# A change to a kernel

A Trainium2 kernel in raw Bass. Each change is traced through the code before it is run; then its result is given, and at the end why.

## The inputs

From the reference program:

~~~python
D_MODEL = 1024
BATCH = 1
SEQ = 256
DEPTH = 1
CHUNK = 64
N_ATTN_HEADS = 8
HEAD_DIM = 64
ATTN_WIDTH = N_ATTN_HEADS * HEAD_DIM
CONV_GROUPS = 8
CONV_WIDTH_CH = 512
CONV_K = 3
Q_BLOCK = 128
FFN_HIDDEN = int(math.ceil(8 * D_MODEL / 3 / 256) * 256)
RMS_EPS = 1e-6
_COLS = [ATTN_WIDTH, ATTN_WIDTH, ATTN_WIDTH, N_ATTN_HEADS,
         CONV_WIDTH_CH, CONV_WIDTH_CH, CONV_WIDTH_CH,
         D_MODEL, D_MODEL]
IN_COLS = sum(_COLS)
_SPLITS = list(np.cumsum(_COLS)[:-1])
DEPTH_2 = 2
N_MIXERS = 2
N_HEADS = 8
HEAD_DIM_2 = D_MODEL // N_HEADS
DIFF_HALF = HEAD_DIM_2 // 2
MOBA_BLOCK = 256
MOBA_TOPK = 3
D_FF = -(-8 * D_MODEL // (3 * 256)) * 256
N_BUCKETS = 32
MAX_EXACT = N_BUCKETS // 2
MAX_DISTANCE = 2048
N_MOBA_LAYERS = (DEPTH_2 + 1) // 2
N_DIFF_LAYERS = DEPTH_2 // 2
NEG_INF = -1e30
_drawn_inputs = setup_inputs
def setup_inputs(seed=0):
    out = dict(first_inputs(seed))
    for name, value in second_inputs(seed + 1).items():
        if name != "x":
            out[name + "_2"] = value
    return out
def setup_inputs(seed=0):
    import zlib
    import numpy as np
    out = dict(_drawn_inputs(seed))
    spreads = {}
    factors = {'ada_b_2': 3.645}
    for name, (base, spread) in spreads.items():
        noise = np.random.default_rng([zlib.crc32(name.encode()), seed]).standard_normal(out[name].shape)
        drawn = base * np.exp(spread * noise) if base else spread * noise
        out[name] = __import__('jax').numpy.asarray(drawn.astype(out[name].dtype))
    for name, factor in factors.items():
        out[name] = (out[name] * factor).astype(out[name].dtype)
    return out
~~~

## The kernel

This version passes the check below. Parts that the changes do not touch are left out, as marked.

~~~python
import math
from contextlib import ExitStack
from functools import partial
import concourse.bass as bass
from concourse import mybir
F32 = mybir.dt.float32
F32R = mybir.dt.float32r
ALU = mybir.AluOpType
ACT = mybir.ActivationFunctionType
AX_X = mybir.AxisListType.X
P = 128
S = 256
NT = S // P
D = 1024
KC = D // P
H = 8
HD1 = 64
AW = H * HD1
AC = AW // P
HD2 = D // H
DIFF = HD2 // 2
FF = -(-8 * D // (3 * 256)) * 256
FG = FF // 256
BUCKETS = 32
EPS = 1e-6
NEG = -1e30
LAMBDA_INIT = 0.8 - 0.6 * math.exp(-0.3 * 1)
SLAB = 2048
N_RAW, N_HI, N_LO = 6, 4, 4
AHEAD = 3
COLUMNS = {}
# ... lines 32 to 34 left out
N_COLUMNS = sum(w for _, w in COLUMNS.values())
IDENT, ONES, FLIP, TRI = 0, P, 2 * P, 3 * P
MASK = TRI + NT * S
N_CONST = MASK + S
BIAS_W = 3 * P
class Mark:
    def __init__(self, sem, value):
        self.sem, self.value = sem, value
class Counter:
    def __init__(self, sem):
        self.sem, self.count = sem, 0
    def step(self, n):
        self.count += n
        return Mark(self.sem, self.count)
class Queue:
    def __init__(self, counter):
        self.counter, self.items, self.seen = counter, [], {}
    def wait(self, *marks):
        for m in marks:
            if m is not None and self.seen.get(id(m.sem), 0) < m.value:
                self.seen[id(m.sem)] = m.value
                self.items.append((None, m.sem, m.value))
    def do(self, issue):
        self.items.append((issue, None, 0))
    def step(self, issue):
        m = self.counter.step(1)
        self.items.append((issue, m.sem, 1))
        return m
    def dma(self, issue, counter):
        m = counter.step(16)
        self.items.append((issue, m.sem, 16))
        return m
    def play(self, engine):
        for issue, sem, n in self.items:
            if issue is None:
                engine.wait_ge(sem, n)
            elif sem is None:
                issue()
            else:
                issue().then_inc(sem, n)
def slab_order():
    def ffn(gate_up, down, base):
        order = []
        for g in range(FG):
            order += [(gate_up, base * 2 * FG + g), (gate_up, base * 2 * FG + FG + g)]
            if g:
                order.append((down, base * FG + g - 1))
        return order + [(down, base * FG + FG - 1)]
# ... lines 83 to 86 left out
    order += [("mix", 6 + i) for i in range(8)]
    order += [("branch", i) for i in range(4)] + [("out1", i) for i in (0, 2, 1, 3)]
    order += ffn("gate_up1", "down1", 0)
    for i, name in enumerate(("moba", "diff")):
        for j in range(4):
            order += [(name + "_qk", j), (name + "_qk", 4 + j)]
        order += [(name + "_v", j) for j in range(4)]
        order += [(name + "_o", j) for j in (0, 2, 1, 3)]
        order += ffn("gate_up2", "down2", i)
    return order
def build_program(nc, dram, out):
    with ExitStack() as ctx:
        def sb(name, shape, dt=F32):
            return ctx.enter_context(nc.sbuf_tensor(name, shape, dt))
        def sem(name):
            return ctx.enter_context(nc.semaphore(name))
        raw = [sb(f"raw{i}", [P, SLAB]) for i in range(N_RAW)]
        high = [sb(f"high{i}", [P, SLAB], F32R) for i in range(N_HI)]
        low = [sb(f"low{i}", [P, SLAB], F32R) for i in range(N_LO)]
        x_res = sb("x_res", [P, NT, D])
        h_hi = sb("h_hi", [P, KC, S], F32R)
        h_lo = sb("h_lo", [P, KC, S], F32R)
        y_hi = sb("y_hi", [P, KC, S], F32R)
        y_lo = sb("y_lo", [P, KC, S], F32R)
        work = sb("work", [P, 2 * NT * D])
        work_a = work[:, 0:NT * D]
        work_b = work[:, NT * D:].rearrange("p (k n) -> p k n", k=KC)
        work_v = sb("work_v", [P, NT, D])
        bias = sb("bias", [P, H, S])
        work_b_flat = work[:, NT * D:]
        gain = [sb(f"gain{i}", [P, D]) for i in range(3)]
        ada = sb("ada", [P, SLAB])
        prob = [sb(f"prob{i}", [P, 3 * P]) for i in range(4)]
        prob_t = [sb(f"prob_t{i}", [P, 3 * P]) for i in range(2)]
        const = sb("const", [P, N_CONST])
        cols = sb("cols", [P, N_COLUMNS])
        c_act = sb("c_act", [P, KC])
        mod_cols = sb("mod_cols", [P, 8, KC])
        stat = sb("stat", [P, 32])
        soft = sb("soft", [P, 4, 8])
        lam_sb = sb("lam_sb", [P, 4])
        lam_pr = sb("lam_pr", [P, 2 * DIFF])
        subln_sc = sb("subln_sc", [P, 1])
        wf_raw = sb("wf_raw", [P, KC * H])
        wf_hi = sb("wf_hi", [P, KC * H], F32R)
# ... lines 132 to 135 left out
        psum = [ctx.enter_context(nc.psum_tensor(f"psum{i}", [P, 512], F32)) for i in range(8)]
        bias_dram = nc.dram_tensor("bias_dram", (H, BIAS_W), F32, kind="Internal").ap()
        pe = Queue(Counter(sem("pe_done")))
        act = Queue(Counter(sem("act_done")))
# ... lines 140 to 151 left out
        ident = const[:, IDENT:IDENT + P]
# ... lines 153 to 155 left out
        mask = const[:, MASK:MASK + S]
        def col(name, a=0, n=None):
            o, w = COLUMNS[name]
            return cols[:, o + a:o + a + (w if n is None else n)]
        x_loaded = [sync.dma(partial(nc.sync.dma_start, x_res[:, t, :], dram["x"][t * P:(t + 1) * P, :]), x_in[t]) for t in range(NT)]
        cols_loaded = act.dma(partial(nc.scalar.dma_start, cols[:, :], dram["cols"]), cols_in)
        ident_loaded = act.dma(partial(nc.scalar.dma_start, ident, dram["const"][:, IDENT:IDENT + P]), ident_in)
        bank_free = [[] for _ in range(8)]
        turn = [0]
        def take_bank():
            i = turn[0] % 4
            turn[0] += 1
            pe.wait(*bank_free[i])
            bank_free[i] = []
            return i
# ... lines 171 to 177 left out
        for b, (lo, hi, _) in enumerate(ada_plan):
# ... lines 179 to 187 left out
        def load_next():
            i = loads[0]
            if i >= len(stream):
                return
            loads[0] += 1
            kind, n = stream[i]
            src = dram["ada"][n] if kind == "ada" else dram[main[n][0]][main[n][1]]
            slot = i % N_RAW
            sync.wait(raw_free[slot])
            raw_loaded[i] = sync.dma(partial(nc.sync.dma_start, raw[slot][:, :], src), raw_in[slot])
# ... lines 198 to 202 left out
        def split_slab(i, n, s):
            src, hi, lo = raw[i % N_RAW][:, s], high[n % N_HI][:, s], low[n % N_LO][:, s]
            act.wait(raw_loaded[i], slab_used.get(n - N_HI))
            rounded = act.step(partial(nc.scalar.activation, hi, src, ACT.Copy))
            dve.wait(rounded, slab_used.get(n - N_LO))
            rest = dve.step(partial(nc.vector.tensor_tensor, lo, src, hi.bitcast(F32), ALU.subtract))
            return (rounded, rest), rest
# ... lines 210 to 238 left out
        def next_slab(name, index, ahead=AHEAD):
            n = used[0]
            used[0] += 1
            assert main[n] == (name, index), (main[n], name, index)
            while (n + ahead not in slab_split) and done_items[0] < len(stream):
                split_next()
            pe.wait(*slab_split[n])
            return n, high[n % N_HI], low[n % N_LO]
        def slab_done(n, mark):
            slab_used[n] = mark
            while pending:
                pending.pop(0)()
        def weights_still(name, index, hi, lo, ready, kcs, n_chunks):
            n, wh, wl = next_slab(name, index)
            wh = wh[:, :].rearrange("p (k n) -> p k n", k=kcs)
            wl = wl[:, :].rearrange("p (k n) -> p k n", k=kcs)
            banks = []
            for j0 in range(0, n_chunks, 2):
                banks.append(take_bank())
                for k in range(kcs):
                    pe.wait(*ready(k))
                    for j in (j0, j0 + 1):
                        o = psum[banks[-1]][:, (j - j0) * S:(j - j0 + 1) * S]
                        a, b = wh[:, k, j * P:(j + 1) * P], wl[:, k, j * P:(j + 1) * P]
                        first, last = k == 0 and j == j0, k == kcs - 1
                        pe.do(partial(nc.tensor.matmul, o, a, hi(k), start=first, stop=False))
                        pe.do(partial(nc.tensor.matmul, o, a, lo(k), start=False, stop=False))
                        issue = partial(nc.tensor.matmul, o, b, hi(k), start=False, stop=last and j > j0)
                        mark = pe.step(issue) if last and j > j0 else pe.do(issue)
            slab_done(n, mark)
            return banks, mark
        def weights_moving(name, parts, hi, lo, ready, kcs, k_all):
            slabs = []
            for i, (index, k0, blocks) in enumerate(parts):
                n, wh, wl = next_slab(name, index, AHEAD - i)
                slabs.append((n, k0, blocks, *(w[:, :].rearrange("p (k n) -> p k n", k=kcs) for w in (wh, wl))))
            marks = {}
            for t in range(NT):
                for c in sorted({c for _, _, blocks, _, _ in slabs for c in blocks}):
                    o = psum[4 + 2 * t + c][:, :]
                    for n, k0, blocks, wh, wl in slabs:
                        if c not in blocks:
                            continue
                        j = blocks.index(c)
                        for k in range(kcs):
                            if n == 0 and k == kcs // 2:
                                pe.wait(*second_half)
                            pe.wait(*ready(k0 + k))
                            a, b = hi(k0 + k, t), lo(k0 + k, t)
                            vh, vl = wh[:, k, j * 512:(j + 1) * 512], wl[:, k, j * 512:(j + 1) * 512]
                            first, last = k0 + k == 0, k0 + k == k_all - 1
                            if first:
                                pe.wait(*bank_free[4 + 2 * t + c])
                                bank_free[4 + 2 * t + c] = []
                            pe.do(partial(nc.tensor.matmul, o, a, vh, start=first, stop=False))
                            pe.do(partial(nc.tensor.matmul, o, a, vl, start=False, stop=False))
                            issue = partial(nc.tensor.matmul, o, b, vh, start=False, stop=last)
                            if k == kcs - 1:
                                marks[t, c] = pe.step(issue)
                            else:
                                pe.do(issue)
                        if t == NT - 1 and c == blocks[-1]:
                            slab_done(n, marks[t, c])
            return marks
        gain_ready = [None] * 3
        gain_used = [None] * 3
        def load_gain(slot, src):
            pool.wait(gain_used[slot])
            gain_used[slot] = None
            gain_ready[slot] = pool.dma(partial(nc.gpsimd.dma_start, gain[slot][:, :], src.partition_broadcast(P)), gain_in[slot])
        gain_slot = {(0, 0): 2, (0, 1): 0, (1, 0): 1, (1, 1): 2}
        mod_ready = {}
        def finish_ada(block, summed, halves=(0, 1)):
# ... lines 312 to 314 left out
            for half in halves:
                section = 2 * b + half
                part, what = divmod(section, 3)
                if what < 2:
                    i = take_bank()
                    for k in range(KC):
                        a = ada[:, half * D + k * P:half * D + (k + 1) * P]
                        issue = partial(nc.tensor.matmul, psum[i][:, k:k + 1], a, ones[:, 0:1], start=True, stop=True)
                        last = pe.step(issue) if k == KC - 1 else pe.do(issue)
                    dve.wait(last)
                    place = mod_cols[:, 4 * layer + 2 * part + (1 - what), :]
                    if what == 0:
                        got = dve.step(partial(nc.vector.tensor_copy, place, psum[i][:, 0:KC]))
                    else:
                        g = col(f"g{layer}{2 * part}")
                        got = dve.step(partial(nc.vector.scalar_tensor_tensor,
                            out=place, in0=psum[i][:, 0:KC], scalar=1.0, in1=g, op0=ALU.add, op1=ALU.mult))
                    bank_free[i] = [got]
                    mod_ready[layer, part, what] = got
                else:
                    slot = gain_slot[layer, part]
                    assert gain_used[slot] is None and gain_ready[slot] is not None
                    for c in range(2):
                        i = take_bank()
                        a = ada[:, half * D + c * 512:half * D + (c + 1) * 512]
                        last = pe.step(partial(nc.tensor.matmul, psum[i][:, :], ones, a, start=True, stop=True))
                        dve.wait(last, gain_ready[slot])
                        g = gain[slot][:, c * 512:(c + 1) * 512]
                        got = dve.step(partial(nc.vector.tensor_tensor, g, psum[i][:, :], g, ALU.mult))
                        bank_free[i] = [got]
                    gain_ready[slot] = got
            ada_state["free"] = last
        minus_half = sb("minus_half", [P, NT * H])
        halves_ready = pool.step(partial(nc.gpsimd.memset, minus_half[:, :], -0.5))
        def inverse_rms(sums, n, given):
            pool.wait(given, halves_ready)
            return pool.step(partial(nc.gpsimd.tensor_tensor, sums, sums, minus_half[:, 0:n], ALU.pow))
        h_used = [None]
        work_used = [None]
        def half_of(t, c):
            return slice((2 * t + c) * 512, (2 * t + c + 1) * 512)
        def square_half(src, ready, t, c, base):
            act.wait(ready)
            return act.step(partial(
                nc.scalar.activation, work_b_flat[:, half_of(t, c)], src, ACT.Square, scale=D ** -0.5,
                accum_out=stat[:, base + 2 * t + c:base + 2 * t + c + 1]))
        def join_halves(squares, t, base):
            a = stat[:, base + 2 * t:base + 2 * t + 1]
            dve.wait(*squares)
            m = dve.step(partial(nc.vector.scalar_tensor_tensor, out=a, in0=a, scalar=EPS,
                                 in1=stat[:, base + 2 * t + 1:base + 2 * t + 2], op0=ALU.add, op1=ALU.add))
            return a, inverse_rms(a, 1, m)
        def square_x(t, x_ready):
            return join_halves([square_half(x_res[:, t, c * 512:(c + 1) * 512], x_ready[c], t, c, 0) for c in range(2)], t, 0)
        def scale_x(t, r):
            dve.wait(r[1])
            return [dve.step(partial(nc.vector.tensor_scalar, work_a[:, half_of(t, c)], x_res[:, t, c * 512:(c + 1) * 512],
                                     r[0], None, ALU.mult)) for c in range(2)]
        def turn_normed(normed, scale, shift, given, between=None):
            pe.wait(ident_loaded)
            banks = [take_bank() for _ in range(KC // 2)]
            turned = [None] * KC
            for t in range(NT):
                for k in range(KC):
                    pe.wait(normed[t][k // (KC // 2)])
                    o = psum[banks[k // 2]][:, (k % 2) * S + t * P:(k % 2) * S + (t + 1) * P]
                    issue = partial(nc.tensor.transpose, o, work_a[:, t * D + k * P:t * D + (k + 1) * P], ident)
                    turned[k] = pe.step(issue) if t == NT - 1 and k % 2 else pe.do(issue)
            ready = []
            for b in range(KC // 2):
                act.wait(turned[2 * b + 1], *given)
                full = []
                for k in (2 * b, 2 * b + 1):
                    o = psum[banks[b]][:, (k % 2) * S:(k % 2 + 1) * S]
                    if shift is None:
                        full.append(act.step(partial(nc.scalar.activation, work_b[:, k, :], o, ACT.Copy, scale=scale[:, k:k + 1])))
                    else:
                        full.append(act.step(partial(nc.scalar.activation, work_b[:, k, :], o, ACT.Identity,
                                                     scale=scale[:, k:k + 1], bias=shift[:, k:k + 1])))
                bank_free[banks[b]] = [full[-1]]
                for s, m in [(slice(k, k + 1), full[k]) for k in range(2)] if b == 0 else [(slice(2 * b, 2 * b + 2), full[1])]:
                    dve.wait(m, h_used[0])
                    hi = dve.step(partial(nc.vector.tensor_copy, h_hi[:, s, :], work_b[:, s, :]))
                    dve.wait(hi)
                    lo = dve.step(partial(
                        nc.vector.tensor_tensor, h_lo[:, s, :], work_b[:, s, :], h_hi[:, s, :].bitcast(F32), ALU.subtract))
                    ready += [(hi, lo)] * (s.stop - s.start)
                if b == 0 and between:
                    between()
            work_used[0] = lo
            return lambda k: ready[k]
        def gain_product(t, c, slot, ready):
            dve.wait(ready)
            m = dve.step(partial(nc.vector.tensor_tensor, work_a[:, half_of(t, c)],
                                 psum[4 + 2 * t + c][:, :], gain[slot][:, c * 512:(c + 1) * 512], ALU.mult))
            bank_free[4 + 2 * t + c] = [ready, m]
            return m
        def post_norm(marks, slot, then=None):
            act.wait(work_used[0])
            dve.wait(work_used[0], gain_ready[slot])
            x_ready, normed, r_x = [], [], None
            for t in range(NT):
                squares = []
                for c in range(2):
                    squares.append(square_half(psum[4 + 2 * t + c][:, :], marks[t, c], t, c, 4))
                    if c == 0:
                        gained = gain_product(t, c, slot, squares[c])
                if r_x:
                    normed.append(scale_x(t - 1, r_x))
                a, r = join_halves(squares, t, 4)
                gained = gain_product(t, 1, slot, squares[1])
                dve.wait(r, gained)
                x_ready.append([dve.step(partial(
                    nc.vector.scalar_tensor_tensor, out=x_res[:, t, c * 512:(c + 1) * 512], in0=work_a[:, half_of(t, c)],
                    scalar=a, in1=x_res[:, t, c * 512:(c + 1) * 512], op0=ALU.mult, op1=ALU.add)) for c in range(2)])
                if t == NT - 1:
                    gain_used[slot] = gained
                    gain_ready[slot] = None
                    while at_norm:
                        at_norm.pop(0)()
                    at_norm.extend(at_next)
                    at_next.clear()
                if then:
                    r_x = square_x(t, x_ready[t])
            if not then:
                return x_ready
            normed.append(scale_x(NT - 1, r_x))
            return turn_normed(normed, *then())
        h_of = (lambda k: h_hi[:, k, :], lambda k: h_lo[:, k, :])
        h_tok = (lambda k, t: h_hi[:, k, t * P:(t + 1) * P], lambda k, t: h_lo[:, k, t * P:(t + 1) * P])
        y_tok = (lambda k, t: y_hi[:, k, t * P:(t + 1) * P], lambda k, t: y_lo[:, k, t * P:(t + 1) * P])
        y_used = [None]
        work_v_used = [None]
        def feed_forward(gate_up, down, base, ready, meanwhile={}):
            hidden_ready, hidden_used = {}, {}
            hidden = (lambda k, t: y_hi[:, k % 8, t * P:(t + 1) * P], lambda k, t: y_lo[:, k % 8, t * P:(t + 1) * P])
            def down_groups(*groups):
                m = weights_moving(down, [(base * FG + g, 2 * g, (0, 1)) for g in groups], *hidden,
                                   lambda k: hidden_ready[k // 2], 2, 2 * FG)
                for g in groups:
                    hidden_used[g] = m[NT - 1, 1]
                return m
            for g in range(FG):
                (gate,), gate_done = weights_still(gate_up, base * 2 * FG + g, *h_of, ready, KC, 2)
                s = slice(2 * (g % 4), 2 * (g % 4) + 2)
                tmp = work_v[:, g % 2, :].rearrange("p (a k n) -> p a k n", a=2, k=2)
                pair = lambda i: psum[i][:, :].rearrange("p (k n) -> p k n", k=2)
                act.wait(gate_done, work_v_used[0])
                silu = act.step(partial(nc.scalar.activation, tmp[:, 0], pair(gate), ACT.Silu))
                bank_free[gate] = [silu]
                (up,), up_done = weights_still(gate_up, base * 2 * FG + FG + g, *h_of, ready, KC, 2)
                dve.wait(silu, up_done)
                full = dve.step(partial(nc.vector.tensor_tensor, tmp[:, 1], pair(up), tmp[:, 0], ALU.mult))
                bank_free[up] = [full]
                act.wait(full, hidden_used.get(g - 4), y_used[0])
                hi = act.step(partial(nc.scalar.activation, y_hi[:, s, :], tmp[:, 1], ACT.Copy))
                dve.wait(hi, full)
                lo = dve.step(partial(nc.vector.tensor_tensor,
                    y_lo[:, s, :], tmp[:, 1], y_hi[:, s, :].bitcast(F32), ALU.subtract))
                hidden_ready[g] = (hi, lo)
                if 0 < g < FG - 1:
                    down_groups(g - 1)
                if g in meanwhile:
                    meanwhile[g]()
            h_used[0] = up_done
            m = down_groups(FG - 2, FG - 1)
            y_used[0] = m[NT - 1, 1]
            work_v_used[0] = lo
            return m
        prob_turn, prob_t_turn = [0], [0]
        prob_free, prob_t_free = [None] * 4, [None] * 2
        W0, W1 = slice(0, P), slice(P, 3 * P)
        def exp_sum(b, top):
            z, s = prob[b], soft[:, b, :]
            act.wait(top)
            for t, w in enumerate((W0, W1)):
                ex = act.step(partial(nc.scalar.activation, z[:, w], z[:, w], ACT.Exp, bias=s[:, t:t + 1],
                                      accum_out=s[:, 2 + t:3 + t]))
            dve.wait(ex)
            return dve.step(partial(nc.vector.reciprocal, s[:, 4:6], s[:, 2:4]))
        def next_prob(score_done):
            b = prob_turn[0] % 4
            prob_turn[0] += 1
            dve.wait(score_done, prob_free[b])
            return b
        def softmax_decayed(i, score_done, h):
            b = next_prob(score_done)
            z, s = prob[b], soft[:, b, :]
            for t, w in enumerate((W0, W1)):
                last = dve.step(partial(
                    nc.vector.scalar_tensor_tensor, out=z[:, w], in0=psum[i][:, w], scalar=c_q[:, t * H + h:t * H + h + 1],
                    in1=mask[:, P:S] if t == 0 else mask, op0=ALU.add, op1=ALU.add))
            bank_free[i] = [last]
            dve.wait(last)
            for t, w in enumerate((W0, W1)):
                top = dve.step(partial(nc.vector.tensor_reduce, s[:, t:t + 1], z[:, w], AX_X, ALU.max, negate=True))
            return b, exp_sum(b, top)
        def softmax_biased(i, score_done, head_bias):
            b = next_prob(score_done)
            z, s = prob[b], soft[:, b, :]
            for t, w in enumerate((W0, W1)):
                last = dve.step(partial(
                    nc.vector.tensor_tensor_reduce, out=z[:, w], in0=psum[i][:, w], in1=head_bias[:, P:S] if t == 0 else head_bias,
                    scale=1.0, scalar=-3e38, op0=ALU.add, op1=ALU.max, accum_out=s[:, 6 + t:7 + t]))
            bank_free[i] = [last]
            dve.wait(last)
            top = dve.step(partial(nc.vector.tensor_scalar, s[:, 0:2], s[:, 6:8], -1.0, None, ALU.mult))
            return b, exp_sum(b, top)
        def scale_prob(b, inv):
            z, s = prob[b], soft[:, b, :]
            dve.wait(inv)
            for t, w in enumerate((W0, W1)):
                last = dve.step(partial(nc.vector.tensor_scalar, z[:, w], z[:, w], s[:, 4 + t:5 + t], None, ALU.mult))
            return last
        def turn_psum(b, ready):
            z = prob[b]
            i = take_bank()
            pe.wait(ready)
            for c in range(3):
                issue = partial(nc.tensor.transpose, psum[i][:, c * P:(c + 1) * P], z[:, c * P:(c + 1) * P], ident)
                turned = pe.step(issue) if c == 2 else pe.do(issue)
            prob_free[b] = turned
            return i, turned
        def turn_prob(b, ready):
            i, turned = turn_psum(b, ready)
            u = prob_t_turn[0] % 2
            prob_t_turn[0] += 1
            act.wait(turned, prob_t_free[u])
            copied = act.step(partial(nc.scalar.activation, prob_t[u][:, :], psum[i][:, 0:3 * P], ACT.Copy))
            bank_free[i] = [copied]
            return u, copied
        def scores(q, k, more=None):
            i = take_bank()
            for t, w in enumerate((W0, W1)):
                o = psum[i][:, w]
                issue = partial(nc.tensor.matmul,
                    o, q[:, t * P:(t + 1) * P], k[:, 0:(t + 1) * P], start=True, stop=more is None)
                if more is None:
                    m = pe.step(issue)
                else:
                    pe.do(issue)
                    m = more(i, t)
            return i, m
        def token_values(name, blocks, ready, after=lambda n: None):
            done = values_done
            done.clear()
            for c in range(blocks):
                for half in range(2):
                    m = weights_moving(name, [(2 * c + half, half * KC // 2, (c,))], *h_tok, ready, KC // 2, KC)
                    if half:
                        for t in range(NT):
                            act.wait(m[t, c], work_v_used[0])
                            i = 4 + 2 * t + c
                            done.append(act.step(partial(
                                nc.scalar.activation, work_v[:, t, c * 512:(c + 1) * 512], psum[i][:, :], ACT.Copy)))
                            bank_free[i] = [done[-1]]
                    after(2 * c + half)
            return done
        values_done = []
        act.wait(cols_loaded)
        c_ready = act.step(partial(nc.scalar.activation, c_act[:, :], col("c"), ACT.Silu))
        load_next()
        const_loaded = sync.dma(partial(nc.sync.dma_start, const[:, ONES:], dram["const"][:, ONES:]), const_in)
        wf_loaded = sync.dma(partial(nc.sync.dma_start, wf_raw[:, :], dram["wf"]), wf_in)
        for _ in range(N_RAW - 1):
            load_next()
        r_x = [square_x(t, [x_loaded[t]] * 2) for t in range(NT)]
        normed = [scale_x(t, r_x[t]) for t in range(NT)]
        done_items[0] = 1
        slab_split[0], _ = split_slab(0, 0, slice(0, SLAB // 2))
        second_half = []
        def split_second_half():
            marks, raw_free[0] = split_slab(0, 0, slice(SLAB // 2, SLAB))
            second_half.extend(marks)
            load_next()
        ready = turn_normed(normed, col("mix_pre"), None, [cols_loaded], split_second_half)
        act.wait(wf_loaded)
        wf_rounded = act.step(partial(nc.scalar.activation, wf_hi[:, :], wf_raw[:, :], ACT.Copy))
        dve.wait(wf_rounded)
        wf_rest = dve.step(partial(nc.vector.tensor_tensor, wf_lo[:, :], wf_raw[:, :], wf_hi[:, :].bitcast(F32), ALU.subtract))
        def forget_logits(n):
            if n == 0:
                gate_bank.append(take_bank())
                o = psum[gate_bank[0]][0:H, 0:S]
                pe.wait(wf_rest)
                for k in range(KC):
                    pe.wait(*ready(k))
                    vh, vl = wf_hi[:, k * H:(k + 1) * H], wf_lo[:, k * H:(k + 1) * H]
                    pe.do(partial(nc.tensor.matmul, o, vh, h_hi[:, k, :], start=k == 0, stop=False))
                    pe.do(partial(nc.tensor.matmul, o, vh, h_lo[:, k, :], start=False, stop=False))
                    m = pe.step(partial(nc.tensor.matmul, o, vl, h_hi[:, k, :], start=False, stop=k == KC - 1))
                dve.wait(m)
                gate_bank.append(dve.step(partial(nc.vector.tensor_copy, logits, o)))
            else:
                pe.wait(gate_bank[1])
                for t in range(NT):
                    m = pe.step(partial(nc.tensor.transpose, psum[gate_bank[0]][:, t * H:(t + 1) * H],
                                        logits[:, t * P:(t + 1) * P], ident[0:H, 0:H]))
                prob_free[3] = m
                gate_bank.append(m)
        gate_bank, logits = [], prob[3][0:H, 0:S]
        token_values("v1", 1, ready, forget_logits)
        fb, _, f_done = gate_bank
        qT = work_b[:, 0:AC, :]
        kT = work_b[:, AC:2 * AC, :]
        qk_ready = {}
        heads1 = []
# ... lines 622 to 625 left out
            def minus_c(i, t):
                for c in range(t + 1):
                    o = psum[i][:, t * P + c * P:t * P + (t + 1) * P]
                    a = nlogf[:, c * H + h:c * H + h + 1].to_broadcast([P, P])
                    b = tri[c][:, c * P:(t + 1) * P]
                    issue = partial(nc.tensor.matmul, o, a, b, start=False, stop=c == t)
                    m = pe.step(issue) if c == t else pe.do(issue)
                return m
# ... lines 634 to 636 left out
        def finish_first():
            h, i, m = heads1.pop(0)
            dve.wait(cq_ready)
            b, inv = softmax_decayed(i, m, h)
            p_ready = scale_prob(b, inv)
            return h, b, p_ready
        def turn_first(h, b, p_ready):
            turned_first.append((h, *turn_prob(b, p_ready)))
# ... lines 645 to 657 left out
        y_ready = {}
        def split_bank(i, src, k, done, free, scale=None):
            act.wait(done, free)
            if scale is None:
                hi = act.step(partial(nc.scalar.activation, y_hi[:, k, :], src, ACT.Copy))
                dve.wait(hi, done)
                lo = dve.step(partial(nc.vector.tensor_tensor, y_lo[:, k, :], src, y_hi[:, k, :].bitcast(F32), ALU.subtract))
            else:
                hi = act.step(partial(nc.scalar.activation, y_hi[:, k, :], src, ACT.Copy, scale=scale))
                dve.wait(hi, done)
                lo = dve.step(partial(nc.vector.scalar_tensor_tensor,
                    out=y_lo[:, k, :], in0=src, scalar=scale, in1=y_hi[:, k, :].bitcast(F32), op0=ALU.mult, op1=ALU.subtract))
# ... lines 670 to 673 left out
        def attend_first(n):
            if 0 <= n - 3 < H:
                values_first(*turned_first.pop(0))
            if 0 <= n - 2 < H:
                turn_first(*waiting.pop(0))
            if n < H:
                scores_first(n)
                waiting.append(finish_first())
        def first_qk(g, keys):
            (i,), m = weights_still("qk1", 2 * keys + g, *h_of, ready, KC, 2)
            if keys:
                dve.wait(m)
                k = dve.step(partial(nc.vector.tensor_copy, kT[:, 2 * g:2 * g + 2, :], pair(i)))
            else:
                act.wait(m, *ready(KC - 1))
                k = act.step(partial(nc.scalar.activation, qT[:, 2 * g:2 * g + 2, :], pair(i), ACT.Copy, scale=HD1 ** -0.5))
            bank_free[i] = [k]
            qk_ready[g] = qk_ready.get(g, ()) + (k,)
        u, a, l, logf, nlogf = (gate_f[:, i, :] for i in range(5))
        dve.wait(f_done, cols_loaded)
        m = dve.step(partial(nc.vector.tensor_tensor, u, psum[fb][:, 0:NT * H], col("b_f"), ALU.add))
        bank_free[fb] = [m]
# ... lines 696 to 733 left out
        bank_free[cb] = [cq_ready]
# ... lines 735 to 767 left out
        for g in range(2):
# ... lines 769 to 773 left out
            bank_free[i] = [full]
            act.wait(full, y_used[0])
            hi = act.step(partial(nc.scalar.activation, y_hi[:, to, :], ya[:, two, :], ACT.Copy))
            dve.wait(hi, full)
            lo = dve.step(partial(nc.vector.tensor_tensor,
                y_lo[:, to, :], ya[:, two, :], y_hi[:, to, :].bitcast(F32), ALU.subtract))
# ... lines 780 to 796 left out
        h_used[0] = m
        conv_of = (lambda k: y_hi[:, AC + k, :], lambda k: y_lo[:, AC + k, :])
        attn_of = (lambda k: y_hi[:, k, :], lambda k: y_lo[:, k, :])
        merged = {}
        conv_part = {}
        for n in range(2):
            for half in range(2):
                src, rdy = (conv_of, lambda k: conv_ready[k]) if n == 0 else (attn_of, lambda k: y_ready[k])
                banks, m = weights_still("branch", 2 * n + half, *src, rdy, AC, 4)
                for b, i in enumerate(banks):
                    g = 2 * half + b
                    two = slice(2 * g, 2 * g + 2)
                    place = gate_c if n == 0 else gate_a
                    dve.wait(m, gate_ready[n, g])
                    full = dve.step(partial(nc.vector.tensor_tensor,
                        place[:, two, :], pair(i), place[:, two, :], ALU.mult))
                    bank_free[i] = [full]
                    if n == 0:
                        conv_part[g] = full
                        continue
                    dve.wait(full, conv_part[g])
                    full = dve.step(partial(nc.vector.tensor_tensor,
                        gate_a[:, two, :], gate_a[:, two, :], gate_c[:, two, :], ALU.add))
                    act.wait(full, h_used[0])
                    hi = act.step(partial(nc.scalar.activation, h_hi[:, two, :], gate_a[:, two, :], ACT.Copy))
                    dve.wait(hi, full)
                    lo = dve.step(partial(nc.vector.tensor_tensor,
                        h_lo[:, two, :], gate_a[:, two, :], h_hi[:, two, :].bitcast(F32), ALU.subtract))
                    for k in (2 * g, 2 * g + 1):
                        merged[k] = (hi, lo)
        y_used[0] = m
        work_used[0] = full
        work_v_used[0] = m
        def wide_product(name, order, tok, rdy, between=()):
            part = lambda index: (index, index % 2 * KC // 2, (index // 2,))
            for n, index in enumerate(order[:2]):
                weights_moving(name, [part(index)], *tok, rdy, KC // 2, KC)
                for work in between[n:n + 1]:
                    work()
            return weights_moving(name, [part(index) for index in order[2:]], *tok, rdy, KC // 2, KC)
        marks = wide_product("out1", (0, 2, 1, 3), h_tok, lambda k: merged[k])
        h_used[0] = marks[NT - 1, 1]
        ready = post_norm(marks, 0, lambda: (col("ffn_pre"), None, []))
        load_gain(0, dram["norm_g"][0, 3])
        table, hot = prob[0][0:BUCKETS + 1, 0:H], prob[1][0:BUCKETS + 1, :]
        bias_ready, diagonal_in = [], []
        bias_given = [prob_free[0], prob_free[1], work_used[0]]
        def load_table():
            pool.wait(*bias_given)
            pool.dma(partial(nc.gpsimd.dma_start, table, dram["rel_table"]), table_in)
            bias_given.append(pool.dma(partial(nc.gpsimd.dma_start, hot, dram["bucket_of"]), table_in))
        def spread_table():
            i = take_bank()
            pe.wait(bias_given[-1])
            m = pe.step(partial(nc.tensor.matmul, psum[i][0:H, 0:BIAS_W], table, hot, start=True, stop=True))
            dve.wait(m, prob_free[2])
            rows = dve.step(partial(nc.vector.tensor_copy, prob[2][0:H, :], psum[i][0:H, 0:BIAS_W]))
# ... lines 854 to 856 left out
            pool.wait(kept)
            diagonal = bass.AP(bias_dram.tensor, 0, [[1, P], [BIAS_W, H], [1, S]])
            diagonal_in.append(pool.dma(partial(nc.gpsimd.dma_start, bias[:, :, :], diagonal), bias_sig))
            prob_free[0] = prob_free[1] = m
            prob_free[2] = kept
        def flip_bias():
            pe.wait(diagonal_in[0])
            for h in range(0, H, 2):
                i = take_bank()
                two = bias[:, h:h + 2, :]
                flipped = pe.step(partial(nc.tensor.matmul, pair(i), flip, two, start=True, stop=True))
                dve.wait(flipped)
                bias_ready.append(dve.step(partial(nc.vector.tensor_copy, two, pair(i))))
                bank_free[i] = [bias_ready[-1]]
        marks = feed_forward("gate_up1", "down1", 0, ready, {0: load_table, 2: spread_table, 5: flip_bias})
        def modulation(layer, part):
            at = 4 * layer + 2 * part
            return mod_cols[:, at, :], mod_cols[:, at + 1, :], [mod_ready[layer, part, 0], mod_ready[layer, part, 1]]
        ready = post_norm(marks, 1, partial(modulation, 0, 0))
        load_gain(1, dram["norm_g"][1, 1])
        for layer, name in enumerate(("moba", "diff")):
# ... lines 878 to 905 left out
            def turn_head(h):
                b, p_ready = softened[h]
                i, turned = turn_psum(b, p_ready)
                act.wait(turned)
                copied = act.step(partial(nc.scalar.activation, heads[:, h, 0:3 * P], psum[i][:, 0:3 * P], ACT.Copy))
                bank_free[i] = [copied]
                turned_heads[h] = copied
# ... lines 913 to 938 left out
            def head_rms(hs):
                n = NT * len(hs)
                sums = diff_stat[:, NT * hs[0]:NT * hs[0] + n]
                dve.wait(diff_squares[hs[-1]])
                m = dve.step(partial(nc.vector.tensor_scalar, sums, sums, 1.0 / HD2, EPS, ALU.mult, ALU.add))
                return inverse_rms(sums, n, m)
            def norm_heads(hs, r):
                dve.wait(r)
                scaled = {}
                for h in hs:
                    for t in range(NT):
                        w = heads[:, h, t * P:(t + 1) * P]
                        scaled[h] = dve.step(partial(
                            nc.vector.tensor_scalar, w, w, diff_stat[:, NT * h + t:NT * h + t + 1], None, ALU.mult))
                for h in hs:
                    i = take_bank()
                    pe.wait(scaled[h])
                    for t in range(NT):
                        m = pe.step(partial(nc.tensor.transpose, psum[i][:, t * P:(t + 1) * P], heads[:, h, t * P:(t + 1) * P], ident))
                    split_bank(i, psum[i][:, 0:S], h, m, y_used[0], scale=subln_sc[:, 0:1])
                return m
            def attend(n):
                if 0 <= n - 2 < H:
                    turn_head(n - 2)
                if 0 <= n < H:
                    score_head(n)
            for g in range(4):
                two = slice(2 * g, 2 * g + 2)
                (i,), m = weights_still(name + "_qk", g, *h_of, ready, KC, 2)
                act.wait(m, work_used[0])
                q = act.step(partial(nc.scalar.activation, heads[:, two, 0:S], pair(i), ACT.Copy, scale=q_scale))
                bank_free[i] = [q]
                attend(2 * g - 2)
                (i,), m = weights_still(name + "_qk", 4 + g, *h_of, ready, KC, 2)
                act.wait(m)
                k = act.step(partial(nc.scalar.activation, heads[:, two, S:2 * S], pair(i), ACT.Copy))
                bank_free[i] = [k]
                qk_ready[g] = (q, k)
                attend(2 * g - 1)
            rms = []
            def after_values(n):
                attend(H - 2 + n)
                if n == 2:
                    for h in range(4):
                        apply_head(h, values_done)
                    if layer == 1:
                        rms.append(head_rms(range(4)))
            def late_values():
                for h in range(4, H):
                    last_read[0] = apply_head(h, values_done)
                if layer == 1:
                    rms.append(head_rms(range(4, H)))
            def late_norm():
                if layer == 1:
                    last_read[0] = norm_heads(range(4, H), rms[1])
            last_read = [None]
            token_values(name + "_v", 2, ready, after_values)
            h_used[0] = values_done[-1]
            if layer == 1:
                norm_heads(range(4), rms[0])
            marks = wide_product(name + "_o", (0, 2, 1, 3), y_tok, lambda k: y_ready[k], [late_values, late_norm])
            work_v_used[0] = work_used[0] = last_read[0]
            y_used[0] = marks[NT - 1, 1]
            slot = gain_slot[layer, 0]
            ready = post_norm(marks, slot, partial(modulation, layer, 1))
            if layer == 0:
                load_gain(slot, dram["norm_g"][1, 3])
            marks = feed_forward("gate_up2", "down2", layer, ready)
            ready = post_norm(marks, gain_slot[layer, 1], partial(modulation, layer + 1, 0) if layer == 0 else None)
        for t in range(NT):
            for c in range(2):
                sync.wait(ready[t][c])
                s = slice(c * 512, (c + 1) * 512)
                done = sync.dma(partial(nc.sync.dma_start, out[t * P:(t + 1) * P, s], x_res[:, t, s]), stored)
        sync.wait(done)
        block = ctx.enter_context(nc.Block())
        @block.sync
        def _(e):
            sync.play(e)
        @block.scalar
        def _(e):
            act.play(e)
        @block.vector
        def _(e):
            dve.play(e)
        @block.gpsimd
        def _(e):
            pool.play(e)
        @block.tensor
        def _(e):
            pe.play(e)
def kernel(**inputs):
# ... lines 1031 to 1035 left out
    def slabs(w, kcs, width):
        K, N = w.shape
        return put(w.reshape(K // (P * kcs), kcs, P, N // width, width).transpose(3, 0, 2, 1, 4)).reshape(-1, P, kcs * width)
    def columns(v):
        return v.reshape(-1, P).T
# ... lines 1041 to 1093 left out
    dram = {k[3:]: nc.dram_tensor(k, v.shape, mybir.dt.from_np(v.dtype), kind="ExternalInput").ap() for k, v in arrays.items()}
    out = nc.dram_tensor("out", (S, D), F32, kind="ExternalOutput").ap()
# ... lines 1096 to 1099 left out
~~~

## The check

Each version is built for the chip and then run in the instruction-level simulator with its race detector on. The run must end, and the outputs must be finite and agree with the reference within bounds. A version can fail by a data race, a semaphore race, a deadlock, NaN or inf, wrong values, a read of memory that it has not written, or a refusal by the build. The simulator fills memory that was never written with NaN and refuses most reads of bytes that still belong to an earlier tile.

## Change 1, to the kernel above

~~~diff
--- before.py
+++ after.py
@@ -283,7 +283,7 @@
                         for k in range(kcs):
                             if n == 0 and k == kcs // 2:
                                 pe.wait(*second_half)
-                            pe.wait(*ready(k0 + k))
+                            pe.wait(*ready(k0 + k, t))
                             a, b = hi(k0 + k, t), lo(k0 + k, t)
                             vh, vl = wh[:, k, j * 512:(j + 1) * 512], wl[:, k, j * 512:(j + 1) * 512]
                             first, last = k0 + k == 0, k0 + k == k_all - 1
@@ -370,39 +370,46 @@
             dve.wait(r[1])
             return [dve.step(partial(nc.vector.tensor_scalar, work_a[:, half_of(t, c)], x_res[:, t, c * 512:(c + 1) * 512],
                                      r[0], None, ALU.mult)) for c in range(2)]
-        def turn_normed(normed, scale, shift, given, between=None):
-            pe.wait(ident_loaded)
-            banks = [take_bank() for _ in range(KC // 2)]
-            turned = [None] * KC
-            for t in range(NT):
-                for k in range(KC):
-                    pe.wait(normed[t][k // (KC // 2)])
-                    o = psum[banks[k // 2]][:, (k % 2) * S + t * P:(k % 2) * S + (t + 1) * P]
-                    issue = partial(nc.tensor.transpose, o, work_a[:, t * D + k * P:t * D + (k + 1) * P], ident)
-                    turned[k] = pe.step(issue) if t == NT - 1 and k % 2 else pe.do(issue)
-            ready = []
-            for b in range(KC // 2):
-                act.wait(turned[2 * b + 1], *given)
-                full = []
-                for k in (2 * b, 2 * b + 1):
-                    o = psum[banks[b]][:, (k % 2) * S:(k % 2 + 1) * S]
+        def turn_tile(t, normed, scale, shift, given, ready, between=None):
+            w = slice(t * P, (t + 1) * P)
+            four = KC // 2
+            banks, turned = [], []
+            for b in range(2):
+                i = take_bank()
+                pe.wait(ident_loaded, normed[b])
+                for k in range(four):
+                    at = t * D + (b * four + k) * P
+                    issue = partial(nc.tensor.transpose, psum[i][:, k * P:(k + 1) * P], work_a[:, at:at + P], ident)
+                    m = pe.step(issue) if k % 2 else pe.do(issue)
+                    if k % 2:
+                        turned.append(m)
+                banks.append(i)
+            for b in range(2):
+                for k in range(b * four, (b + 1) * four):
+                    act.wait(turned[k // 2], *given)
+                    o = psum[banks[b]][:, k % four * P:(k % four + 1) * P]
                     if shift is None:
-                        full.append(act.step(partial(nc.scalar.activation, work_b[:, k, :], o, ACT.Copy, scale=scale[:, k:k + 1])))
+                        full = act.step(partial(nc.scalar.activation, work_b[:, k, w], o, ACT.Copy, scale=scale[:, k:k + 1]))
                     else:
-                        full.append(act.step(partial(nc.scalar.activation, work_b[:, k, :], o, ACT.Identity,
-                                                     scale=scale[:, k:k + 1], bias=shift[:, k:k + 1])))
-                bank_free[banks[b]] = [full[-1]]
-                for s, m in [(slice(k, k + 1), full[k]) for k in range(2)] if b == 0 else [(slice(2 * b, 2 * b + 2), full[1])]:
-                    dve.wait(m, h_used[0])
-                    hi = dve.step(partial(nc.vector.tensor_copy, h_hi[:, s, :], work_b[:, s, :]))
+                        full = act.step(partial(nc.scalar.activation, work_b[:, k, w], o, ACT.Identity,
+                                                scale=scale[:, k:k + 1], bias=shift[:, k:k + 1]))
+                    n = 2 if b == 0 else four
+                    if k % n < n - 1:
+                        continue
+                    s = slice(k - n + 1, k + 1)
+                    dve.wait(full, h_used[0])
+                    hi = dve.step(partial(nc.vector.tensor_copy, h_hi[:, s, w], work_b[:, s, w]))
                     dve.wait(hi)
                     lo = dve.step(partial(
-                        nc.vector.tensor_tensor, h_lo[:, s, :], work_b[:, s, :], h_hi[:, s, :].bitcast(F32), ALU.subtract))
-                    ready += [(hi, lo)] * (s.stop - s.start)
+                        nc.vector.tensor_tensor, h_lo[:, s, w], work_b[:, s, w], h_hi[:, s, w].bitcast(F32), ALU.subtract))
+                    for c in range(s.start, s.stop):
+                        ready[t, c] = (hi, lo)
+                bank_free[banks[b]] = [full]
                 if b == 0 and between:
                     between()
             work_used[0] = lo
-            return lambda k: ready[k]
+        def of_tiles(ready):
+            return lambda k, t=None: ready[t, k] if t is not None else [m for t in range(NT) for m in ready[t, k]]
         def gain_product(t, c, slot, ready):
             dve.wait(ready)
             m = dve.step(partial(nc.vector.tensor_tensor, work_a[:, half_of(t, c)],
@@ -412,7 +419,7 @@
         def post_norm(marks, slot, then=None):
             act.wait(work_used[0])
             dve.wait(work_used[0], gain_ready[slot])
-            x_ready, normed, r_x = [], [], None
+            x_ready, normed, ready, r_x = [], [], {}, None
             for t in range(NT):
                 squares = []
                 for c in range(2):
@@ -430,6 +437,8 @@
                 if t == NT - 1:
                     gain_used[slot] = gained
                     gain_ready[slot] = None
+                    if then:
+                        turn_tile(0, normed[0], *then(), ready)
                     while at_norm:
                         at_norm.pop(0)()
                     at_norm.extend(at_next)
@@ -439,7 +448,8 @@
             if not then:
                 return x_ready
             normed.append(scale_x(NT - 1, r_x))
-            return turn_normed(normed, *then())
+            turn_tile(NT - 1, normed[-1], *then(), ready)
+            return of_tiles(ready)
         h_of = (lambda k: h_hi[:, k, :], lambda k: h_lo[:, k, :])
         h_tok = (lambda k, t: h_hi[:, k, t * P:(t + 1) * P], lambda k, t: h_lo[:, k, t * P:(t + 1) * P])
         y_tok = (lambda k, t: y_hi[:, k, t * P:(t + 1) * P], lambda k, t: y_lo[:, k, t * P:(t + 1) * P])
@@ -450,7 +460,7 @@
             hidden = (lambda k, t: y_hi[:, k % 8, t * P:(t + 1) * P], lambda k, t: y_lo[:, k % 8, t * P:(t + 1) * P])
             def down_groups(*groups):
                 m = weights_moving(down, [(base * FG + g, 2 * g, (0, 1)) for g in groups], *hidden,
-                                   lambda k: hidden_ready[k // 2], 2, 2 * FG)
+                                   lambda k, t: hidden_ready[k // 2], 2, 2 * FG)
                 for g in groups:
                     hidden_used[g] = m[NT - 1, 1]
                 return m
@@ -587,7 +597,10 @@
             marks, raw_free[0] = split_slab(0, 0, slice(SLAB // 2, SLAB))
             second_half.extend(marks)
             load_next()
-        ready = turn_normed(normed, col("mix_pre"), None, [cols_loaded], split_second_half)
+        tiles = {}
+        turn_tile(0, normed[0], col("mix_pre"), None, [cols_loaded], tiles, split_second_half)
+        turn_tile(1, normed[1], col("mix_pre"), None, [cols_loaded], tiles)
+        ready = of_tiles(tiles)
         act.wait(wf_loaded)
         wf_rounded = act.step(partial(nc.scalar.activation, wf_hi[:, :], wf_raw[:, :], ACT.Copy))
         dve.wait(wf_rounded)
@@ -834,7 +847,7 @@
                 for work in between[n:n + 1]:
                     work()
             return weights_moving(name, [part(index) for index in order[2:]], *tok, rdy, KC // 2, KC)
-        marks = wide_product("out1", (0, 2, 1, 3), h_tok, lambda k: merged[k])
+        marks = wide_product("out1", (0, 2, 1, 3), h_tok, lambda k, t: merged[k])
         h_used[0] = marks[NT - 1, 1]
         ready = post_norm(marks, 0, lambda: (col("ffn_pre"), None, []))
         load_gain(0, dram["norm_g"][0, 3])
@@ -996,7 +1009,7 @@
             h_used[0] = values_done[-1]
             if layer == 1:
                 norm_heads(range(4), rms[0])
-            marks = wide_product(name + "_o", (0, 2, 1, 3), y_tok, lambda k: y_ready[k], [late_values, late_norm])
+            marks = wide_product(name + "_o", (0, 2, 1, 3), y_tok, lambda k, t: y_ready[k], [late_values, late_norm])
             work_v_used[0] = work_used[0] = last_read[0]
             y_used[0] = marks[NT - 1, 1]
             slot = gain_slot[layer, 0]
~~~

### Trace

1. The diff, hunk by hunk.
 - `weights_moving`: `ready(k0 + k)` becomes `ready(k0 + k, t)`.
 - `turn_normed` becomes `turn_tile`. One call handles one 128-token tile and takes two of banks 0-3 rather than four. It writes `work_b[:, k, w]` on ScalarE and `h_hi`/`h_lo[:, s, w]` on VectorE, and it fills the dictionary `ready[t, c]`. `of_tiles` wraps that dictionary.
 - `post_norm`: a new dictionary. Tile 0 is turned inside the loop at `t == NT - 1`, before `at_norm` is emptied and before `square_x(1)`. Tile 1 is turned at the end.
 - `down_groups`, the `out1` call and the `_o` call: their lambdas take `(k, t)`.
 - Prologue: two `turn_tile` calls, the first with `split_second_half`.

2. Signatures. `weights_moving` always passes two arguments. Its callers are `down_groups`, `wide_product` (three lambdas, all changed or `of_tiles`) and `token_values`, which passes the `of_tiles` lambda. `weights_still` calls `ready(k)` with one argument, and `of_tiles` then gives a flat list of four marks: hi and lo for both tiles. `*ready(KC - 1)` in `first_qk` and `*ready(k)` in `forget_logits` unpack the same list. `conv_ready`, `y_ready` and `merged` in the "branch" product still take one argument through `weights_still`. These places agree.

3. Keys of `ready`. For b=0, n=2: k=0 continues; k=1 gives s=0:2; k=2 continues; k=3 gives s=2:4. For b=1, n=4: 4%4=0, 5%4=1 and 6%4=2 continue, and k=7 gives s=4:8. All of `ready[t, 0..7]` are set. Each DVE wait is on the last `full`, and the ScalarE queue's completion count covers the earlier ones. No hole here.

4. Bank contents. For b=0 a bank i is taken and four transposes go to columns 0:128, 128:256, 256:384 and 384:512, which is 2048 bytes: exactly one bank. For b=1 another bank holds k=4..7. Shapes and sizes are legal, and transposes of F32 into F32 PSUM are as before.

5. Marks of those transposes. `m = pe.step(issue) if k % 2 else pe.do(issue)` and `turned.append(m)` on odd k give four marks: after k=1, k=3 (first bank), k=5 and k=7 (second bank). On ScalarE, `act.wait(turned[k // 2], *given)` runs per k.
 - k=0: waits for `turned[0]`, the mark after the transpose of k=1.
 - k=2: waits for `turned[1]`, after k=3.
 - k=4: waits for `turned[2]`, after k=5.
 - k=7: waits for `turned[3]`, after k=7.
 
 Question: when ScalarE reads columns 0:128 of the first bank, may TensorE still be writing that bank? The PE queue has the transposes for k=2 and k=3 right behind k=1 with no wait between them, and they target columns 256:512 of the same bank on all 128 partitions. ScalarE is released at the k=1 mark. Nothing makes PE hold k=2 and k=3 until ScalarE has finished k=0 and k=1, and nothing makes ScalarE wait for k=3. The Trainium skill's PSUM page says that a TensorE write and a ScalarE read on one bank and quadrant raise a collision even at disjoint columns, and that the hardware does not arbitrate.

6. The removed code at the same place. There, bank b held only k=2b and 2b+1, both tiles, and the mark was taken at `t == NT - 1 and k % 2`, the last write into that bank. So ScalarE read only finished banks. The new layout puts four chunks in one bank but keeps a mark per two chunks. The rest of the kernel orders engines within a bank: `gain_product` has `dve.wait(ready)` on ScalarE's square of the same bank, and `split_bank` has `dve.wait(hi, done)`.

7. First occurrence. The prologue calls `turn_tile(0, normed[0], col("mix_pre"), ...)`. Its PE waits are `ident_loaded` and `normed[0][0]`, both met before k=0. The extra ScalarE wait is `cols_loaded`, which was already waited for on that queue for `c_act`. If ScalarE is idle at the k=1 mark, its read of k=0 overlaps PE's k=2. It is unordered in any case, in every one of the `turn_tile` calls and in both banks.

8. `work_b` in `post_norm`. `square_half` uses `work_b_flat[:, half_of(t, c)]` as scratch output. For t=1, `half_of` gives columns 1024:1536 and 1536:2048, which in `work_b` (k*256 + n) are k=4..7 in full. `turn_tile(0, ...)` now writes `work_b[:, 4..7, 0:128]` on ScalarE, and DVE reads them in the copy to `h_hi[:, 4:8, 0:128]` and the subtraction to `h_lo`. Then `square_x(1, x_ready[1])` writes columns 1024:2048 on ScalarE. Its `act.wait(x_ready[c])` refers to DVE steps that come before those reads on the DVE queue. Question: does another printed wait hold ScalarE until `lo`? Between the two calls only the `at_norm` items run, whose contents are in left-out lines; the printed part of `finish_ada` has no ScalarE wait. On the printed lines the overwrite is a second unordered pair, and a loss would put x² into the low 128 tokens of h.

9. Prologue scratch: there, both `square_x` and both `scale_x` calls precede the first `turn_tile`, so the overwrite of step 8 does not arise. Step 5's pair does.

10. Other points, briefly. `then()` is now called before `at_norm` is emptied, and `modulation` reads `mod_ready[layer, part, 0]` at build time. Whether an `at_norm` item sets that key in the same `post_norm` depends on left-out lines, so no verdict rests on it. `work_a` tile 0 is read by PE while `scale_x(1)` writes columns 1024:2048: disjoint. `h_used[0]` is waited for on DVE before each h write. `bank_free[banks[b]] = [full]` is the last reader of its bank, so reuse by `take_bank` is ordered.

11. Weighing. The earliest fault is the PSUM pair in the prologue: a ScalarE read of chunks 0 and 1 against TensorE transposes 2 and 3 in one bank, with no semaphore between them. It recurs at every call. The `work_b` overwrite comes later, in `post_norm`, and is of the same class. A build-time key error remains possible but unsupported by the printed lines. The forecast is a data race report, most likely a PSUM bank conflict in the first `turn_tile`.

Verdict before the run: it fails with a data race (chance of passing: 6 in 100).

### Result

The version failed with a data race.

~~~text
PsumBankConflict: PSUM bank conflict (core 0): Activation READ(psum0) and the earlier PE WRITE(psum0) both use PSUM bank 0, partitions 0-31, and nothing orders them: the earlier instruction is PE instruction #4 and engine Activation is only synchronized with PE instructions through #2.
Prior Instruction I-3244 :  PE Matmult out=[dt.float32@psum0_set+384:[[512, 128], [1, 128]]] in=[dt.float32@const_set:[[1152, 128], [1, 128]], dt.float32@work_set+384:[[4096, 128], [1, 128]]] start_tensor_calc=True stop_tensor_calc=True is_transpose=True tile_size=(128, 128) tile_position=(0, 0)  update:S[pe_done]++1
Current Instruction I-488 : ACT Activation wait:S[pe_done]>=1 out=[dt.float32@work_set+2048:[[4096, 128], [1, 128]]] in=[dt.float32@psum0_set:[[512, 128], [1, 128]], 0, dt.float32@cols_set:[[341, 128], [1, 1]], 0] func=ActivationFunctionType.Copy  update:S[act_done]++1
~~~

## Trying a fix

Step 5: I-488 reads psum0 at `pe_done` 1 (PE #2), while I-3244, PE #4, writes column 384. Reads need each bank's last mark, `turned[2 * b + 1]`. Step 8's `work_b` overwrite needs `work_used[0]`; the scratch write before tile 0's turn gets `squares[1]`.

~~~diff
--- before.py
+++ after.py
@@ -387,5 +387,5 @@
             for b in range(2):
                 for k in range(b * four, (b + 1) * four):
-                    act.wait(turned[k // 2], *given)
+                    act.wait(turned[2 * b + 1], *given)
                     o = psum[banks[b]][:, k % four * P:(k % four + 1) * P]
                     if shift is None:
@@ -439,5 +439,7 @@
                     gain_ready[slot] = None
                     if then:
+                        act.wait(squares[1])
                         turn_tile(0, normed[0], *then(), ready)
+                        act.wait(work_used[0])
                     while at_norm:
                         at_norm.pop(0)()
~~~

Each bank is now read only after its fourth transpose, and `square_x` of tile 1 starts only after VectorE's last read of tile 0 in `work_b`. Every added wait names a mark issued earlier, so no cycle arises. The build already finished, so `then()` finds its keys. The risk left is a left-out line that relied on the old order, or PE reading tile 0 of `h_hi` while tile 1 is written at interleaved, disjoint columns. Chance of passing: 84 in 100.

The patched version passed the check.

The pass confirms that waiting for each bank's last write removes the reported conflict. It cures the fault, though the patched version was not run on a chip. It gives up ScalarE's reading of half a bank beside TensorE's later transposes into that same bank. `act.wait(work_used[0])` also holds back tile 1's squares until tile 0's copies end. That wait and `act.wait(squares[1])` were not tested alone, so neither is proven necessary.

## Why change 1 failed

The Trainium skill's PSUM page gives the rule: TensorE and ScalarE accesses to one bank and quadrant must be kept apart, even at disjoint columns. The removed `turn_normed` kept it, since its mark at `t == NT - 1 and k % 2` fell on the bank's last write.

A chip is exposed too: the page measured overlapping pairs of this kind as error 1004, with mostly wrong reads. Whether these two overlap there is not run.

The trace in hindsight. The forecast was right, and steps 5 and 7 decided it: the kind of pair and its first place are those of the report. Step 2 slips on two details that decide nothing. `merged` goes through `weights_moving` with the changed `out1` lambda, not through `weights_still`. The printed code passes `wide_product` two lambdas; the third changed one is that of `down_groups`.

Step 8's second pair was not reached by the failing run, and it rested partly on unseen `at_norm` items. The patched version orders it with `act.wait(work_used[0])`, but no run shows that pair as a fault.

Step 10's doubt about `mod_ready` keys is settled: the failing version built.

To carry over. When a change packs more TensorE outputs into one PSUM bank, check that each write into a bank and quadrant that another engine reads either ends before that read starts or waits for it, even when the columns differ.
